# A change to a kernel

A Trainium2 kernel in Tile for eight cores. Each change is traced through the code before it is run; then its result is given, and at the end why.

## The inputs

From the reference program:

~~~python
D_MODEL = 1024
BATCH = 1
SEQ = 512
DEPTH = 2
GRID_W = 64
CTX_LEN = 256
EPS = 1e-6
N_MOD = 6
ATTN_HEADS = 8
ATTN_KV_HEADS = 2
HEAD_DIM = 64
AXIS_DIM = HEAD_DIM // 2
ROPE_THETA = 10000.0
Q_BLOCK = 128
SSM_HEADS = 8
SSM_HEAD_DIM = 64
SSM_D_INNER = SSM_HEADS * SSM_HEAD_DIM
SSM_GROUPS = 2
SSM_STATE = 64
SSM_CONV_W = 3
SSM_CHUNK = 128
SSM_CONV_DIM = SSM_D_INNER + 2 * SSM_GROUPS * SSM_STATE
Q_DIM = ATTN_HEADS * HEAD_DIM
KV_DIM = ATTN_KV_HEADS * HEAD_DIM
IDX_K = Q_DIM
IDX_V = IDX_K + KV_DIM
IDX_Z = IDX_V + KV_DIM
IDX_XBC = IDX_Z + SSM_D_INNER
IDX_DT = IDX_XBC + SSM_CONV_DIM
IN_PROJ_DIM = IDX_DT + 2 * SSM_HEADS
MIX_OUT_DIM = Q_DIM + SSM_D_INNER
SC_CONV_W = 3
FFN_HIDDEN = -(-(8 * D_MODEL) // (3 * 256)) * 256
N_EVEN = (DEPTH + 1) // 2
N_ODD = DEPTH // 2
kernel_name = "hybrid_gqa_ssd_shortconv_dit_block"
~~~

## The kernel

This version passes the check below. Parts that the changes do not touch are left out, as marked.

~~~python
# ... lines 1 to 3 stand in the diff
BF = mybir.dt.bfloat16
F32 = mybir.dt.float32
# ... lines 6 to 12 stand in the diff
SHARE = {
    "YOA": "wo", "YOB": "sco", "H2A": "Hl", "wgu1": "wa2", "wd1": "wa1", "scw": "W", "H3A": "H1A", "H3B": "H1B",
    "part0A": "pT", "slots0A": "wa0", "part0B": "rope", "slots0B": "sel",
    "part1A": "pT", "slots1A": "wa0", "part1B": "rope", "slots1B": "sel",
    "sgA": "rq", "sgB": "vds", "gbs": "qc1", "usA": "qg", "usB": "WG", "yoA": "qc2", "yoB": "rs", "MB": "tmp0",
    "hidA": "qsq", "hidB": "bxT", "x3A": "x0A", "x3B": "x0B",
}
def input_shard_spec():
    return {
# ... lines 22 to 32 left out
def rope_tables():
    t = np.arange(512)
    row, col = (t // 64).astype(np.float32), (t % 64).astype(np.float32)
    inv = (1.0 / (10000.0 ** (np.arange(0, 32, 2, dtype=np.float32) / np.float32(32)))).astype(np.float32)
    ang = np.concatenate([row[:, None] * inv, col[:, None] * inv], -1).astype(np.float32)
# ... lines 38 to 54 left out
def small_constants():
# ... lines 56 to 64 left out
    return np.concatenate([np.eye(128, dtype=np.float32), blk, rot] + masks, 1)
class InOrder:
    def __init__(self, tc, engine):
        self.tc, self.engine, self.strict = tc, engine, True
    def __getattr__(self, name):
        method = getattr(self.engine, name)
        def call(*args, **kwargs):
            ins = method(*args, **kwargs)
            return self.tc.keep_in_program_order(ins) if self.strict else ins
        return call
def kernel(tc, ins, outs):
    nc = tc.nc
    P = nc.gpsimd
    PE, V, S = InOrder(tc, nc.tensor), InOrder(tc, nc.vector), InOrder(tc, nc.scalar)
    PE.strict = False
    out = outs[0]
    np_bf = mybir.dt.np(BF)
    cst_d = nc.inline_tensor(np.ascontiguousarray(constants()), name="cst_table")
    sel_d = nc.inline_tensor(np.ascontiguousarray(row_selectors().astype(np_bf)), name="sel_table")
    rope_d = nc.inline_tensor(np.ascontiguousarray(rope_tables()), name="rope_table")
    csb_d = nc.inline_tensor(np.ascontiguousarray(small_constants().astype(np_bf)), name="csb_table")
# ... lines 86 to 94 stand in the diff
            return psa.tile([128, 512], F32, name="bank")
        def bankb():
            return psa.tile([128, 1024], BF, name="bank")
        def bank2():
            return psb.tile([128, 1024], F32, name="bank2")
        def table(name):
            S.preload_act_table_set(name)
        def warm(ps, n):
            for _ in range(n):
                tc.keep_in_program_order(PE.matmul(ps, onesb[:], warmb[:], start=True, stop=True))
        LOGEXP, SILU = "natural_log_exp_and_others", "silu_and_others"
        dma, dma2 = InOrder(tc, nc.sync).dma_start, S.dma_start
        def after(load, ins):
            tc.add_manual_dep(
                load.ins,
                ins.ins.name,
                mybir.DependencyInfo(mybir.DependencyClass.Sync, mybir.DependencyReason.DATA),
                reason="bulk load behind an exchange",
            )
        def gather(pieces, kind="repeat"):
            outs_ = [p[1] for p in pieces]
            with tc.collective(replica_groups=G8, shared_outs=outs_, sems=len(pieces)) as cc:
                for (make, o, i, pat), sem in zip(pieces, cc.sems):
                    if make is not None:
                        make()
                    inc = cc.remote_dma_broadcast_einops(o, i, remote_sem=sem, **{kind: pat})
                    cc.wait_inc(sem, inc, acquire=[o])
                return cc.last_trigger
        table(LOGEXP)
        wa0 = T([128, 2048], BF, "wa0")
        dma(out=wa0[:], in_=ins["ada_w"][0, :, 0:2048])
        cc2 = T([128, 2], BF, "cc2")
        dma2(out=cc2[:, 0:1], in_=ins["c"].rearrange("a p -> p a"))
        dma2(out=cc2[:, 1:2], in_=ins["c_ctx"].rearrange("(p a) -> p a", a=1))
# ... lines 129 to 131 left out
        dma(out=xr[64:96], in_=ins["ctx"][0])
        pid = nc.sync.partition_id()
        grp = pid // 4
        dma(out=xr[0:64], in_=ins["x"][0, bass.ds(pid * 64, 64), :])
        vec1 = T([128, 128], BF, "vec1")
        dma2(out=vec1[0:96], in_=ins["ada_b"].rearrange("l (r p) -> (l r) p", p=128))
        dma2(out=vec1[96:112], in_=ins["norm_mix"].rearrange("l (r p) -> (l r) p", p=128))
        dma2(out=vec1[112:128], in_=ins["norm_ffn"].rearrange("l (r p) -> (l r) p", p=128))
        wv = ins["hy_w_in"][0].rearrange("(k p) n -> p k n", p=128)
# ... lines 141 to 159 stand in the diff
        P.dma_start(out=vec2[32:40, 64:128], in_=ins["hy_ssm_norm"][0].rearrange("(r p) -> r p", p=64))
        bs = T([128, 8], BF, "bs")
        P.dma_start(out=bs[:, 0:2], in_=ins["hy_dt_bias"][0].rearrange("a b -> (a b)").partition_broadcast(128))
# ... lines 163 to 175 stand in the diff
        onesf = T([128, 128], F32, "onesf")
        V.memset(onesf[:], 1.0)
        warmb = T([128, 512], BF, "warmb")
        V.memset(warmb[:], 1.0)
        epst = T([128, 1], F32, "epst")
        V.memset(epst[:], EPS)
        def rsqrt(dst, src, n):
            S.activation(dst, src, AF.Ln, bias=epst[0 : dst.shape[0]], scale=1.0 / n)
            S.activation(dst, dst, AF.Exp, scale=-0.5)
        ce = T([128, 2], F32, "ce")
        S.activation(ce[:], cc2[:], AF.Exp, scale=-1.0)
        V.tensor_scalar_add(ce[:], ce[:], 1.0)
        V.reciprocal(ce[:], ce[:])
        cs = T([128, 2], BF, "cs")
        V.tensor_tensor(cs[:], cc2[:], ce[:], OP.mult)
        pa = bank()
        for j in range(16):
            PE.matmul(pa[:, 2 * j : 2 * j + 2], wa0[:, j * 128 : j * 128 + 128], cs[:], start=True, stop=True)
# ... lines 194 to 197 left out
        S.activation(junk[:], xr[:], AF.Square, accum_out=ssx[:])
        rsx = T([96, 1], F32, "rsx")
        rsqrt(rsx[:], ssx[:], 1024)
        dfull = T([96, 96], F32, "dfull")
        V.tensor_scalar(dfull[:], eyeb[0:96, 0:96], rsx[:], None, OP.mult)
# ... lines 203 to 206 left out
        after(w_first, gather([(None, MA[:], ma[:], "R p f -> S p R f")]))
        xn = bank2()
# ... lines 209 to 213 left out
        tp = bankb()
        PE.transpose(tp[:, 0:128], vec1[:], eyeb)
        V.tensor_copy(vT[:], tp[:, 0:128])
# ... lines 217 to 222 left out
        V.tensor_reduce(mo[:].rearrange("p m k w -> p (m k w)"), MA[:].rearrange("p r f -> p f r"), AX.X, OP.add)
        S1 = T([128, 8, 2], F32, "S1")
        B1 = T([128, 8, 2], F32, "B1")
        V.tensor_tensor(S1[:], mo[:, 1], b1[:].unsqueeze(2).to_broadcast([128, 8, 2]), OP.add)
        V.tensor_tensor(S1[:], S1[:], nmix[:, 0, :].unsqueeze(2).to_broadcast([128, 8, 2]), OP.mult)
        V.tensor_tensor(B1[:], mo[:, 0], adab[:, 0, 0, :].unsqueeze(2).to_broadcast([128, 8, 2]), OP.add)
# ... lines 229 to 232 left out
        def h0(k0, k1, w):
            a, b, Hd = ((0, 64, Hl), (64, 96, Hc))[w]
            def f():
                n = [128, k1 - k0, b - a]
                V.tensor_tensor(tmp0[:, k0:k1, a:b], xnv[:, k0:k1, a:b], S1[:, k0:k1, w : w + 1].to_broadcast(n), OP.mult)
                V.tensor_tensor(ho[:, k0:k1, a:b], tmp0[:, k0:k1, a:b], B1[:, k0:k1, w : w + 1].to_broadcast(n), OP.add)
            return f, Hd[:, k0:k1], ho[:, k0:k1, a:b], "R p k f -> S p k R f"
        trig0 = gather([h0(0, 2, 0), h0(0, 4, 1), h0(2, 4, 0), h0(4, 6, 0), h0(4, 8, 1), h0(6, 8, 0)])
        rope = T([128, 1024], F32, "rope")
        after(dma(out=rope[:], in_=rope_d[:]), trig0)
        cstt = T([128, 256], F32, "cstt")
        dma(out=cstt[:], in_=cst_d[:])
        sel = T([48, 15, 128], BF, "sel")
        dma(out=sel[:].rearrange("p r n -> p (r n)"), in_=sel_d[:])
        wa1 = T([128, 4096], BF, "wa1")
        wa2 = T([128, 6144], BF, "wa2")
        for j in range(2):
            dma(out=wa1[:, j * 2048 : j * 2048 + 2048], in_=ins["ada_w"][0, :, 2048 + j * 2048 : 4096 + j * 2048])
        for j in range(3):
            dma(out=wa2[:, j * 2048 : j * 2048 + 2048], in_=ins["ada_w"][1, :, j * 2048 : j * 2048 + 2048])
        wo = T([128, 8, 1024], BF, "wo")
        wgu, wd = [], []
        def load_up(l):
            wgu.append(T([128, 2, 8, 352], BF, f"wgu{l}"))
            first = dma(out=wgu[l][:, 0], in_=ins["ffn_w_gate"][l].rearrange("(k p) n -> p k n", p=128))
            dma(out=wgu[l][:, 1], in_=ins["ffn_w_up"][l].rearrange("(k p) n -> p k n", p=128))
            return first
        def load_down(l):
            wd.append(T([128, 3, 1024], BF, f"wd{l}"))
            first = dma(out=wd[l][:, 0:2, :], in_=ins["ffn_w_down"][l, 0:256].rearrange("(k p) n -> p k n", p=128))
            dma(out=wd[l][0:96, 2, :], in_=ins["ffn_w_down"][l, 256:352])
            return first
        dma(out=wo[0:64], in_=ins["hy_w_out"][0, 0:512].rearrange("(r p) n -> p r n", p=64))
        dma(out=wo[64:128], in_=ins["hy_w_out"][0, 512:1024].rearrange("(r p) n -> p r n", p=64))
        upf, lof = cstt[:, 0:128], cstt[:, 128:256]
        rcos, rsin = rope[:, 0:512], rope[:, 512:1024]
        xps = bank()
        xpv = xps[:].rearrange("p (k h t) -> p k h t", k=8, h=2)
        for k in range(8):
            PE.matmul(xps[:, k * 64 : k * 64 + 64], xr[0:64, k * 128 : k * 128 + 128], eyeb[0:64, 0:64], start=True, stop=True)
# ... lines 273 to 302 stand in the diff
        gu = T([128, 514], BF, "gu")
        for t, n in ((pl, 514), (pc, 258), (pz, 514), (gu, 514)):
            P.memset(t[:, 0:1], 0.0)
            P.memset(t[:, n - 1 : n], 0.0)
        qT = T([65, 512], BF, "qT")
        kT = T([65, 768], BF, "kT")
        P.memset(kT[64:65, :], 1.0)
        vb = T([128, 6, 128], BF, "vb")
        P.memset(vb[:, :, 64:128], 1.0)
        PE.strict = True
        qkp, vtp, bxl, czp = bank(), bank(), bank(), bank()
        nq, cx = bank2(), bank2()
        qkc, bxc = cx[:, 0:256], cx[:, 512:768]
        vtv = vtp[:, 0:396].rearrange("p (t n) -> p t n", t=6)
        lat = lambda k: Hl[:, k].rearrange("p r f -> p (r f)")
        ctx_ = lambda k: Hc[:, k].rearrange("p r f -> p (r f)")
        def in_qk(k):
            PE.matmul(qkp[:], W[:, k, 0:128], lat(k), start=(k == 0), stop=(k == 7))
            PE.matmul(qkc, W[:, k, 0:128], ctx_(k), start=(k == 0), stop=(k == 7))
        def in_v(k):
            for i in range(6):
                tok = lat(k)[:, i * 128 : i * 128 + 128] if i < 4 else ctx_(k)[:, (i - 4) * 128 : (i - 3) * 128]
                PE.matmul(vtv[:, i, :], tok, W[:, k, 128:194], start=(k == 0 and i == 0), stop=(k == 7), skip_group_check=True)
        def in_bx(k):
            PE.matmul(bxl[:], W[:, k, 194:322], lat(k), start=(k == 0), stop=(k == 7))
            PE.matmul(bxc, W[:, k, 194:322], ctx_(k), start=(k == 0), stop=(k == 7))
        def in_cz(k):
            PE.matmul(czp[:], W[:, k, 322:450], lat(k), start=(k == 0), stop=(k == 7))
        warm(qkp[:], NWARM)
        for k in range(2):
            in_qk(k)
# ... lines 334 to 339 stand in the diff
            in_v(k)
        qsq = T([128, 768], BF, "qsq")
        S.activation(qsq[:, 0:512], qkp[:], AF.Square)
        S.activation(qsq[:, 512:768], qkc, AF.Square)
        gq = v2[:, 19:20]
        qg = T([128, 768], BF, "qg")
        V.tensor_scalar(qg[:, 0:512], qkp[:], gq, None, OP.mult)
        V.tensor_scalar(qg[64:128, 512:768], qkc[64:128], gq[64:128], None, OP.mult)
        qc1 = T([128, 512], F32, "qc1")
        P.tensor_tensor(qc1[:], qg[:, 0:512], rcos, OP.mult)
        PE.matmul(nq[:, 0:512], blk, qsq[:, 0:512], start=True, stop=True)
        PE.matmul(nq[:, 512:768], blk, qsq[:, 512:768], start=True, stop=True)
        rot = bank()
        PE.matmul(rot[:], rotm, qg[:, 0:512], start=True, stop=True)
        dtr = T([128, 6, 2], F32, "dtr")
        V.tensor_tensor(dtr[:], vtv[:, :, 64:66], bs[:, 0:2].unsqueeze(1).to_broadcast([128, 6, 2]), OP.add)
        dta = T([128, 6, 2], F32, "dta")
        V.scalar_tensor_tensor(dta[:], dtr[:], -1.0, dtr[:], OP.mult, OP.max)
        V.tensor_copy(vb[:, :, 0:64], vtv[:, :, 0:64])
        rq = T([128, 768], F32, "rq")
        rsqrt(rq[:], nq[:, 0:768], 64)
        S.activation(dta[:], dta[:], AF.Exp, scale=-1.0)
        S.activation(dta[:], dta[:], AF.Ln, bias=onesf[:, 0:1])
        qc2 = T([128, 512], F32, "qc2")
        V.tensor_tensor(qc2[:], rot[:], rsin, OP.mult)
        V.tensor_tensor(qc2[:], qc2[:], qc1[:], OP.add)
        V.tensor_tensor(kT[0:64, 0:512], qc2[64:128], rq[64:128, 0:512], OP.mult)
        P.tensor_tensor(kT[0:64, 512:768], qg[64:128, 512:768], rq[64:128, 512:768], OP.mult)
        V.tensor_tensor(qT[0:64, :], qc2[0:64], rq[0:64, 0:512], OP.mult)
        nm = T([128, 4], F32, "nm")
        def rowmax(i):
            sp_ = bank2()
# ... lines 372 to 376 left out
        S.copy(pz[:, 1:513], czp[:])
# ... lines 378 to 381 left out
        da = T([128, 6, 2], F32, "da")
        V.scalar_tensor_tensor(dt[:], dtr[:], 0.0, dta[:], OP.max, OP.add)
        V.tensor_scalar(lnd[:], dt[:], 1e-18, None, OP.max)
        S.activation(lnd[:], lnd[:], AF.Ln)
        table(SILU)
        V.scalar_tensor_tensor(da[:], dt[:], -1.0, na[:].unsqueeze(1).to_broadcast([128, 6, 2]), OP.mult, OP.mult)
        rowmax(0)
        for k in range(6, 8):
            in_bx(k)
        zs = T([128, 512], F32, "zs")
        S.activation(zs[64:128], pz[64:128, 1:513], AF.Silu)
        S.copy(pl[:, 1:513], bxl[:])
        S.copy(pc[:, 1:257], bxc)
# ... lines 395 to 411 stand in the diff
        pk = T([128, 16], F32, "pk")
        V.tensor_copy(pk[:, 0:8].rearrange("p (d t) -> p d t", d=2), acol[:, 0:2, 0:4])
        V.tensor_scalar(pk[:, 8:16].rearrange("p (d t) -> p d t", d=2), adj[:, :, 0:4], -1.0, None, OP.mult)
        p48 = T([128, 3, 16], BF, "p48")
        for j in range(2):
            V.tensor_copy(p48[:, j, :], pk[:])
# ... lines 418 to 438 stand in the diff
        S.activation(xbl[:], yl[:], AF.Silu, bias=v2[:, 11:12])
        S.activation(xbc[:], yc, AF.Silu, bias=v2[:, 11:12])
# ... lines 441 to 450 stand in the diff
            PE.matmul(D[:], sel[:, d, :], rA[:].rearrange("p c n -> p (c n)"), start=False, stop=False)
# ... lines 452 to 457 stand in the diff
        decay(1, nbb)
        R = bank()
        PE.matmul(R[:], sel[:, 2, :], rA[:].rearrange("p c n -> p (c n)"), start=True, stop=True)
        ER = T([128, 512], BF, "ER")
        S.activation(ER[:], R[:], AF.Exp)
        tpm = psb.tile([128, 2048], BF, name="bank2")
        for i in range(4):
            PE.transpose(tpm[0:1, i * 128 : i * 128 + 128], nmb[:, i : i + 1], eyeb)
        V.tensor_copy(qT[64:65, :], tpm[0:1, 0:512])
        tpb = bankb()
        for i in range(6):
            src = xbl[:, i * 128 : i * 128 + 128] if i < 4 else xbc[:, (i - 4) * 128 : (i - 3) * 128]
            PE.transpose(tpb[:, i * 128 : i * 128 + 128], src, eyeb)
        bxT = T([128, 6, 128], BF, "bxT")
        V.tensor_copy(bxT[:], tpb[:, 0:768].rearrange("p (t n) -> p t n", t=6))
        opb = bank2()
        op_ = opb[:, 0:512]
        ssb = bank2()
# ... lines 476 to 478 left out
        def keys(j):
            sp_ = bank()
            PE.matmul(sp_[:], kT[:, j * 128 : j * 128 + 128], qT[:], start=True, stop=True)
            S.activation(pT[:, j, :], sp_[:], AF.Exp)
# ... lines 483 to 487 left out
        P.tensor_tensor(Wm[:], E[:, 0, :], E[:, 1, :], OP.add)
        xw = T([128, 6, 2, 64], BF, "xw")
        for d in range(2):
            V.tensor_tensor(xw[:, :, d, :], bxT[:, :, 64:128], wS[:, d, :].unsqueeze(2).to_broadcast([128, 6, 64]), OP.mult)
# ... lines 492 to 495 left out
        for i in range(5):
            PE.matmul(stv[0:64, i, :], bxT[:, FCH[i], 0:64], xw[:, FCH[i], 0, :], start=True, stop=True)
            PE.matmul(stv[64:128, i, :], bxT[:, BCH[i], 0:64], xw[:, BCH[i], 1, :], start=True, stop=True)
# ... lines 499 to 502 left out
        Cs = T([128, 512], BF, "Cs")
        for j in range(1, 5):
            V.scalar_tensor_tensor(Hs[:, j, :], Hs[:, j - 1, :], cd2[:, j : j + 1], stv[:, j, :], OP.mult, OP.add)
            P.tensor_copy(Hb[64:128, 4 - j, :], Hs[64:128, j, :])
            if j == 1:
                V.tensor_tensor(Cs[:], C2[:], ER[:], OP.mult)
            if j == 2:
                V.tensor_tensor(WG[:], gp, Wm[:], OP.mult)
# ... lines 511 to 524 stand in the diff
        keys(5)
        yp = bank()
        for c in range(4):
            cc_ = slice(c * 128, c * 128 + 128)
            PE.matmul(yp[64:128, cc_], bxT[:, c, 64:128], WG[:, cc_], start=True, stop=False)
            PE.matmul(yp[64:128, cc_], Hb[:, c, :], Cs[:, cc_], start=False, stop=True)
        values(4)
        values(5)
# ... lines 533 to 535 left out
        V.scalar_tensor_tensor(ysk[64:128], xbl[64:128], dsk[64:128], yp[64:128], OP.mult, OP.add)
        V.tensor_tensor(mixv[64:128], ysk[64:128], zs[64:128], OP.mult)
        rs = T([64, 512], F32, "rs")
        S.activation(rs[:], op_[64:128], AF.Ln)
        S.activation(rs[:], rs[:], AF.Exp, scale=-1.0)
        V.tensor_tensor(mixv[0:64], op_[0:64], rs[:], OP.mult)
        Mv = T([128, 80], F32, "Mv")
        V.tensor_reduce(Mv[:], MB[:].rearrange("p r f -> p f r"), AX.X, OP.add)
        V.tensor_tensor(Mv[:], Mv[:], vT[:, 16:96], OP.add)
        M0 = Mv[:, 0:32].rearrange("p (m k) -> p m k", m=4)
        M1 = Mv[:, 32:80].rearrange("p (m k) -> p m k", m=6)
        def scale_vec(name, sc, nrm):
            t = T([128, 8], F32, name)
            V.scalar_tensor_tensor(t[:], sc, 1.0, nrm, OP.add, OP.mult)
            return t[:]
        A0f = scale_vec("A0f", M0[:, 2, :], nffn[:, 0, :])
        A1m = scale_vec("A1m", M1[:, 1, :], nmix[:, 1, :])
        A1f = scale_vec("A1f", M1[:, 4, :], nffn[:, 1, :])
        mx = T([128, 8, 64], BF, "mx")
        mxy = T([128, 8, 64], BF, "mxy")
        mixs = mix[:].rearrange("p s h i -> p s (h i)")
        trig1 = gather(
            [
                (None, mxy[64:128], mixs[64:128], "R p S f -> S p R f"),
                (None, mx[0:64], mixs[0:64], "R p S f -> S p R f"),
            ],
            kind="rearrange",
        )
        after(load_up(0), trig1)
        load_down(0)
        sqm = T([128, 8, 64], BF, "sqm")
# ... lines 567 to 573 stand in the diff
            PE.matmul(gsv, onesb[64:128, 0:64], sqv[64:128, h], start=(h == 0), stop=(h == 3))
        gr = T([128, 2, 64], F32, "gr")
        rsqrt(gr[64:128], gsv, 256)
# ... lines 577 to 600 stand in the diff
            hsb = T([128, 8, 32], BF, "hsb" + "AB"[h])
            Hn = T([128, 8, 8, 32], BF, name + "AB"[h])
            def mk(k0, k1):
                def f():
                    V.tensor_tensor(xa[:, k0:k1], xa[:, k0:k1], r[:, k0:k1], OP.mult)
                    V.tensor_tensor(hsb[:, k0:k1], xa[:, k0:k1], bk(B)[:, k0:k1], OP.add)
# ... lines 607 to 615 stand in the diff
                for i, (a, b_) in enumerate(sz):
                    m = b_ - a
                    for w in range(2):
                        PE.matmul(gb[i][0:m, w * 256 : w * 256 + 256], wgu[l][:, w, k, a:b_], Hn[:, :, k, :], start=(k == 0 and w == 0), stop=(k == 7), skip_group_check=True)
            table(SILU)
            hid = T([128, 3, 256], BF, "hid" + "AB"[h])
            sg = T([128, 3, 256], F32, "sg" + "AB"[h])
            for i, (a, b_) in enumerate(sz):
                m = b_ - a
                S.activation(sg[0:m, i, :], gb[i][0:m, 0:256], AF.Silu)
# ... lines 626 to 743 stand in the diff
~~~

## The check

Each version is built for the chip and then run in the instruction-level simulator with its race detector on. The run must end, and the outputs must be finite and agree with the reference within bounds. A version can fail by a data race, a semaphore race, a deadlock, NaN or inf, wrong values, a read of memory that it has not written, or a refusal by the build. The simulator fills memory that was never written with NaN and refuses most reads of bytes that still belong to an earlier tile. Tile gives a tile its slot at its first write; tiles of one tag take their slots in the order in which the code first writes them, while other ready work may be reordered; a deadlock over slots is found when the kernel is built.

## Change 1, to the kernel above

~~~diff
--- before.py
+++ after.py
@@ -1,3 +1,4 @@
+from contextlib import ExitStack
 import numpy as np
 import concourse.bass as bass
 from concourse import mybir
@@ -6,7 +7,7 @@
 AF = mybir.ActivationFunctionType
 OP = mybir.AluOpType
 AX = mybir.AxisListType
-NWARM = 12
+NWARM = 9
 G8 = [list(range(8))]
 EPS = 1e-6
 ALL = ("core_a", "core_b", "hbm")
@@ -86,9 +87,11 @@
     oh_d = nc.inline_tensor(np.eye(8, dtype=np.float32), name="onehot_table")
     with (
         tc.sbuf_pool(name="sb", bufs=1) as sb,
-        tc.psum_pool(name="psa", bufs=4) as psa,
-        tc.psum_pool(name="psb", bufs=2) as psb,
+        ExitStack() as front,
+        ExitStack() as back,
     ):
+        psa = front.enter_context(tc.psum_pool(name="psa", bufs=4))
+        psb = front.enter_context(tc.psum_pool(name="psb", bufs=2))
         def T(shape, dt, name):
             return sb.tile(shape, dt, name=SHARE.get(name, name))
         def bank():
@@ -141,19 +144,10 @@
         W = T([128, 8, 450], BF, "W")
         dma(out=W[:, :, 0:64], in_=wv[:, :, bass.ds(pid * 64, 64)])
         dma(out=W[:, :, 64:128], in_=wv[:, :, bass.ds(grp * 64 + 512, 64)])
-        dma(out=W[:, :, 128:192], in_=wv[:, :, bass.ds(grp * 64 + 640, 64)])
+        cw = ins["hy_conv_w"][0]
+        cb = ins["hy_conv_b"]
         vec2 = T([40, 128], BF, "vec2")
         V.memset(vec2[:], 1.0)
-        cw = ins["hy_conv_w"][0]
-        cb = ins["hy_conv_b"]
-        dma(out=vec2[8:11, 0:64], in_=cw[:, bass.ds(grp * 64 + 512, 64)])
-        dma(out=vec2[8:11, 64:128], in_=cw[:, bass.ds(pid * 64, 64)])
-        dma(out=vec2[11:12, 0:64], in_=cb[:, bass.ds(grp * 64 + 512, 64)])
-        dma(out=vec2[11:12, 64:128], in_=cb[:, bass.ds(pid * 64, 64)])
-        dma(out=vec2[12:15, 0:64], in_=cw[:, bass.ds(grp * 64 + 640, 64)])
-        dma(out=vec2[15:16, 0:64], in_=cb[:, bass.ds(grp * 64 + 640, 64)])
-        dma(out=vec2[15:16, 64:128], in_=cb[:, bass.ds(grp * 64 + 640, 64)])
-        dma(out=vec2[16:19], in_=ins["sc_conv_w"][0][:, bass.ds(pid * 128, 128)])
         P.dma_start(out=vec2[0:8], in_=ins["final_norm"].rearrange("(r p) -> r p", p=128))
         P.dma_start(out=vec2[19:20, 0:64], in_=ins["hy_q_norm"][:, :])
         P.dma_start(out=vec2[19:20, 64:128], in_=ins["hy_k_norm"][:, :])
@@ -163,13 +157,24 @@
         P.dma_start(out=bs[:, 2:4], in_=ins["hy_a_log"][0].rearrange("a b -> (a b)").partition_broadcast(128))
         P.dma_start(out=bs[:, 4:5], in_=ins["hy_d_skip"][0].partition_broadcast(128))
         wdt = T([128, 8, 2, 8], BF, "wdt")
-        w_first = dma(out=wdt[:].rearrange("p k d h -> p k (d h)"), in_=wv[:, :, 2048:2064])
+        w_first = dma(out=W[:, :, 128:192], in_=wv[:, :, bass.ds(grp * 64 + 640, 64)])
+        dma(out=wdt[:].rearrange("p k d h -> p k (d h)"), in_=wv[:, :, 2048:2064])
         oh = T([128, 8], F32, "oh")
         dma(out=oh[:], in_=oh_d[bass.ds(pid, 1), :].rearrange("a b -> (a b)").partition_broadcast(128))
         dma(out=W[:, :, 194:258], in_=wv[:, :, bass.ds(grp * 64 + 1792, 64)])
         dma(out=W[:, :, 258:322], in_=wv[:, :, bass.ds(pid * 64 + 1280, 64)])
         dma(out=W[:, :, 322:386], in_=wv[:, :, bass.ds(grp * 64 + 1920, 64)])
         dma(out=W[:, :, 386:450], in_=wv[:, :, bass.ds(pid * 64 + 768, 64)])
+        dma(out=vec2[8:11, 0:64], in_=cw[:, bass.ds(grp * 64 + 512, 64)])
+        dma(out=vec2[8:11, 64:128], in_=cw[:, bass.ds(pid * 64, 64)])
+        dma(out=vec2[11:12, 0:64], in_=cb[:, bass.ds(grp * 64 + 512, 64)])
+        dma(out=vec2[11:12, 64:128], in_=cb[:, bass.ds(pid * 64, 64)])
+        dma(out=vec2[12:15, 0:64], in_=cw[:, bass.ds(grp * 64 + 640, 64)])
+        dma(out=vec2[15:16, 0:64], in_=cb[:, bass.ds(grp * 64 + 640, 64)])
+        dma(out=vec2[15:16, 64:128], in_=cb[:, bass.ds(grp * 64 + 640, 64)])
+        dma(out=vec2[16:19], in_=ins["sc_conv_w"][0][:, bass.ds(pid * 128, 128)])
+        fnb = T([32, 1024], BF, "fnb")
+        dma(out=fnb[:], in_=ins["final_norm"][:].partition_broadcast(32))
         eyeb, blk, rotm, nfb, nbb = (csbt[:, i * 128 : i * 128 + 128] for i in range(5))
         onesb = T([128, 128], BF, "onesb")
         V.memset(onesb[:], 1.0)
@@ -273,30 +278,11 @@
         x0 = [T([128, 8, 32], F32, "x0" + "AB"[h]) for h in range(2)]
         for h in range(2):
             S.copy(x0[h][:], xpv[:, :, h])
-        v2 = T([128, 40], F32, "v2")
-        tp = bankb()
-        PE.transpose(tp[:, 0:40], vec2[:], eyeb[0:40, 0:40])
-        V.tensor_copy(v2[:], tp[:, 0:40])
-        fnorm = v2[:, 0:8]
-        V.tensor_scalar(v2[0:64, 19:20], v2[0:64, 19:20], 0.125, None, OP.mult)
         wdm = T([128, 8, 2, 8], F32, "wdm")
         V.tensor_tensor(wdm[:], wdt[:], oh[:].unsqueeze(1).unsqueeze(1).to_broadcast([128, 8, 2, 8]), OP.mult)
         wds = T([128, 8, 2], F32, "wds")
         V.tensor_reduce(wds[:], wdm[:], AX.X, OP.add)
         V.tensor_copy(W[:, :, 192:194], wds[:])
-        def diags(name, np_, col, dup=1):
-            t = T([np_, 3, dup, np_], BF, name)
-            for j in range(3):
-                for w in range(dup):
-                    V.tensor_scalar(t[:, j, w, :], eyeb[0:np_, 0:np_], v2[0:np_, col + j : col + j + 1], None, OP.mult)
-            return t[:].rearrange("p j w n -> p j (w n)")
-        dgl = diags("dgl", 128, 8)
-        dgz = diags("dgz", 64, 12, 2)
-        dgs = diags("dgs", 128, 16)
-        na = T([128, 2], F32, "na")
-        S.activation(na[:], bs[:, 2:4], AF.Exp)
-        dsk = T([128, 1], F32, "dsk")
-        V.tensor_copy(dsk[:], bs[:, 4:5])
         pl = T([128, 514], BF, "pl")
         pc = T([128, 258], BF, "pc")
         pz = T([128, 514], BF, "pz")
@@ -334,6 +320,26 @@
             in_v(k)
             in_bx(k)
             in_cz(k)
+        v2 = T([128, 40], F32, "v2")
+        v2p = vtp[:, 420:460]
+        PE.matmul(v2p, vec2[:], eyeb[0:40, 0:40], start=False, stop=True, skip_group_check=True)
+        V.tensor_copy(v2[:], v2p)
+        eye = T([128, 128], F32, "eye")
+        P.tensor_copy(eye[:], eyeb)
+        V.tensor_scalar(v2[0:64, 19:20], v2[0:64, 19:20], 0.125, None, OP.mult)
+        def diags(name, np_, col, dup=1):
+            t = T([np_, 3, dup, np_], BF, name)
+            for j in range(3):
+                for w in range(dup):
+                    V.tensor_scalar(t[:, j, w, :], eyeb[0:np_, 0:np_], v2[0:np_, col + j : col + j + 1], None, OP.mult)
+            return t[:].rearrange("p j w n -> p j (w n)")
+        dgl = diags("dgl", 128, 8)
+        dgz = diags("dgz", 64, 12, 2)
+        dgs = diags("dgs", 128, 16)
+        na = T([128, 2], F32, "na")
+        S.activation(na[:], bs[:, 2:4], AF.Exp)
+        dsk = T([128, 1], F32, "dsk")
+        V.tensor_copy(dsk[:], bs[:, 4:5])
         for k in range(2, 8):
             in_qk(k)
         for k in range(2, 8):
@@ -395,17 +401,13 @@
         cvt = bank()
         yc = cvt[:, 0:256]
         cv = cvt[:, 400:424].rearrange("p (a t) -> p a t", a=4)
-        cv2 = cvt[:, 424:429]
         FCH, BCH = (4, 5, 0, 1, 2), (5, 4, 3, 2, 1)
+        daT = da[:].rearrange("p t d -> p d t")
         PE.matmul(cv[:, 0, :], upf, da[:, :, 0], start=True, stop=True)
         PE.matmul(cv[:, 1, :], lof, da[:, :, 1], start=True, stop=True)
-        PE.matmul(cv[:, 2, :], onesf[:], da[:, :, 0], start=True, stop=True)
-        PE.matmul(cv[:, 3, :], onesf[:], da[:, :, 1], start=True, stop=True)
-        for i in range(5):
-            PE.matmul(cv2[0:64, i : i + 1], onesf[:, 0:64], da[:, FCH[i], 0:1], start=True, stop=True)
-            PE.matmul(cv2[64:128, i : i + 1], onesf[:, 0:64], da[:, BCH[i], 1:2], start=True, stop=True)
-        ac = T([128, 29], F32, "ac")
-        V.tensor_copy(ac[:], cvt[:, 400:429])
+        PE.matmul(cv[:, 2:4, :], onesf[:], daT, start=True, stop=True)
+        ac = T([128, 24], F32, "ac")
+        V.tensor_copy(ac[:], cvt[:, 400:424])
         acol = ac[:, 0:24].rearrange("p (a t) -> p a t", a=4)
         adj = T([128, 2, 6], F32, "adj")
         V.tensor_tensor(adj[:], acol[:, 0:2, :], lnd[:].rearrange("p t d -> p d t"), OP.subtract)
@@ -418,21 +420,26 @@
             V.tensor_tensor(pk[:] if j == 0 else p48[:, 2, :], pk[:], p48[:, j, :], OP.subtract)
         wS = T([128, 2, 6], F32, "wS")
         V.tensor_tensor(wS[:], acol[:, 2:4, :], adj[:], OP.subtract)
+        cd2 = T([128, 5], F32, "cd2")
+        P.tensor_copy(cd2[0:64, 0:2], acol[0:64, 2, 4:6])
+        P.tensor_copy(cd2[0:64, 2:5], acol[0:64, 2, 0:3])
+        for i in range(5):
+            P.tensor_copy(cd2[64:128, i : i + 1], acol[64:128, 3, BCH[i] : BCH[i] + 1])
         rowmax(1)
         def conv(dg, src, ps, n, **kw):
             for j in range(3):
                 PE.matmul(ps, dg[:, j, :], src[:, j : j + n], start=(j == 0), stop=(j == 2), **kw)
         yl = bank()
         conv(dgl, pl, yl[:], 512)
-        conv(dgl, pc, yc, 256)
-        yz = bank()
-        conv(dgz, pz[0:64], yz[:], 512)
         t48 = bankb()
         PE.transpose(t48[0:48, 0:128], p48[:].rearrange("p a b -> p (a b)"), eyeb)
         r48 = T([48, 128], BF, "r48")
         V.tensor_copy(r48[:], t48[0:48, 0:128])
         rA = T([48, 4, 128], BF, "rA")
         V.tensor_tensor(rA[:], r48[:].unsqueeze(1).to_broadcast([48, 4, 128]), sel[:, 11:15, :], OP.mult)
+        conv(dgl, pc, yc, 256)
+        yz = bank()
+        conv(dgz, pz[0:64], yz[:], 512)
         xbl = T([128, 512], BF, "xbl")
         xbc = T([128, 256], BF, "xbc")
         C2 = T([128, 512], BF, "C2")
@@ -441,10 +448,15 @@
         S.activation(C2[:], yz[:], AF.Silu, bias=v2[:, 15:16])
         table(LOGEXP)
         rowmax(2)
+        pb_ = bank()
+        def ada(j0, j1):
+            for j in range(j0, j1):
+                wt = wa1[:, j * 128 : j * 128 + 128] if j < 32 else wa2[:, (j - 32) * 128 : (j - 31) * 128]
+                PE.matmul(pb_[:, j : j + 1], wt, cs[:, 0:1], start=True, stop=True)
+        ada(0, 40)
         E = T([128, 2, 512], BF, "E")
         S.activation(wS[:], wS[:], AF.Exp)
-        cd2 = T([128, 5], F32, "cd2")
-        S.activation(cd2[:], ac[:, 24:29], AF.Exp)
+        S.activation(cd2[:], cd2[:], AF.Exp)
         def decay(d, mk):
             D = bank()
             PE.matmul(D[:], eyeb, mk.unsqueeze(1).to_broadcast([128, 4, 128]), start=True, stop=False)
@@ -452,6 +464,11 @@
             PE.matmul(D[:], r48[:], sel[:, 3 + 4 * d : 7 + 4 * d, :].rearrange("p c n -> p (c n)"), start=False, stop=True)
             S.activation(E[:, d, :], D[:], AF.Exp)
         rowmax(3)
+        ada(40, 80)
+        mb = T([128, 80], F32, "mb")
+        S.copy(mb[:], pb_[:, 0:80])
+        MB = T([128, 8, 80], F32, "MB")
+        gather([(None, MB[:], mb[:], "R p f -> S p R f")])
         nmb = T([128, 4], BF, "nmb")
         V.tensor_copy(nmb[:], nm[:])
         decay(0, nfb)
@@ -511,14 +528,6 @@
         V.tensor_copy(Hb[0:64], Hs[0:64, 1:5, :])
         values(1)
         keys(3)
-        pb_ = bank()
-        for j in range(80):
-            wt = wa1[:, j * 128 : j * 128 + 128] if j < 32 else wa2[:, (j - 32) * 128 : (j - 31) * 128]
-            PE.matmul(pb_[:, j : j + 1], wt, cs[:, 0:1], start=True, stop=True)
-        mb = T([128, 80], F32, "mb")
-        S.copy(mb[:], pb_[:, 0:80])
-        MB = T([128, 8, 80], F32, "MB")
-        gather([(None, MB[:], mb[:], "R p f -> S p R f")])
         values(2)
         keys(4)
         values(3)
@@ -567,7 +576,12 @@
         S.activation(sqm[64:128], mxy[64:128], AF.Square)
         mxg = T([128, 8, 64], F32, "mxg")
         V.tensor_tensor(mxg[64:128], mxy[64:128], v2[64:128, 32:40].unsqueeze(2).to_broadcast([64, 8, 64]), OP.mult)
+        front.close()
+        psc = back.enter_context(tc.psum_pool(name="psc", bufs=8))
+        def bank():
+            return psc.tile([128, 512], F32, name="bank")
         gs = bank()
+        warm(gs[:], 5)
         sqv = sqm[:].rearrange("p (g h) t -> p h g t", g=2)
         gsv = gs[64:128, 0:128].rearrange("p (g t) -> p g t", g=2)
         for h in range(4):
@@ -577,24 +591,33 @@
         for g in range(2):
             V.tensor_tensor(mx[64:128, g * 4 : g * 4 + 4], mxg[64:128, g * 4 : g * 4 + 4], gr[64:128, g : g + 1, :].to_broadcast([64, 4, 64]), OP.mult)
         bk = lambda a: a.unsqueeze(2).to_broadcast([128, 8, 32])
-        def proj_res(wt, act, gate, res, name):
-            ps = bank()
-            for kf in range(8):
-                for r in range(8):
-                    PE.matmul(ps[:, kf * 64 : kf * 64 + 64], wt[:, r, kf * 128 : kf * 128 + 128], act[:, r, :], start=(r == 0), stop=(r == 7))
-            pv = ps[:].rearrange("p (k h t) -> p k h t", k=8, h=2)
+        def proj_res(wt, act, gate, res, name, fill):
+            ps = [bank(), bank()]
+            warm(ps[0][:], fill)
             xo = [T([128, 8, 32], F32, name + "AB"[h]) for h in range(2)]
-            for h in range(2):
-                V.tensor_tensor(xo[h][:], pv[:, :, h], bk(gate), OP.mult)
-                V.tensor_tensor(xo[h][:], xo[h][:], res[h][:], OP.add)
+            for j in range(2):
+                for kf in range(4 * j, 4 * j + 4):
+                    o = (kf - 4 * j) * 64
+                    for r in range(8):
+                        PE.matmul(ps[j][:, o : o + 64], wt[:, r, kf * 128 : kf * 128 + 128], act[:, r, :], start=(r == 0), stop=(r == 7))
+                pv = ps[j][:, 0:256].rearrange("p (k h t) -> p k h t", k=4, h=2)
+                jj = slice(4 * j, 4 * j + 4)
+                for h in range(2):
+                    V.tensor_tensor(xo[h][:, jj], pv[:, :, h], bk(gate)[:, jj], OP.mult)
+                    V.tensor_tensor(xo[h][:, jj], xo[h][:, jj], res[h][:, jj], OP.add)
             return xo
-        def norm_gather(xo, A, B, h, name, sp):
+        def norm_stats(xo, A, h, sp):
             xa = T([128, 8, 32], F32, "xa" + "AB"[h])
-            P.tensor_tensor(xa[:], xo[:], bk(A), OP.mult)
             sq_ = T([128, 8, 32], BF, "sq" + "AB"[h])
-            S.activation(sq_[:], xo[:], AF.Square)
-            for k in range(8):
-                PE.matmul(sp, onesb[:], sq_[:, k, :], start=(k == 0), stop=(k == 7))
+            for j in range(2):
+                jj = slice(4 * j, 4 * j + 4)
+                S.activation(sq_[:, jj], xo[:, jj], AF.Square)
+                P.tensor_tensor(xa[:, jj], xo[:, jj], bk(A)[:, jj], OP.mult)
+            def mm():
+                for k in range(8):
+                    PE.matmul(sp, onesb[:], sq_[:, k, :], start=(k == 0), stop=(k == 7))
+            return xa, mm
+        def norm_gather(xa, sp, B, h, name):
             rt = T([128, 32], F32, "rn" + "AB"[h])
             rsqrt(rt[:], sp, 1024)
             r = rt[:].unsqueeze(1).to_broadcast([128, 8, 32])
@@ -607,9 +630,19 @@
                 return f
             t = gather([(mk(4 * j, 4 * j + 4), Hn[:, :, 4 * j : 4 * j + 4, :], hsb[:, 4 * j : 4 * j + 4, :], "R p k f -> S p R k f") for j in range(2)])
             return Hn, t
+        def norm_both(x, A, B, name, fill):
+            got = []
+            for h in range(2):
+                sp = bank()
+                xa, mm = norm_stats(x[h], A, h, sp[:, 0:32])
+                warm(sp[:, 0:512], fill[h])
+                mm()
+                got.append(norm_gather(xa, sp[:, 0:32], B, h, name))
+            return got
         sz = [(0, 128), (128, 256), (256, 352)]
-        def ffn_up(l, Hn, h, hooks={}):
+        def ffn_up(l, Hn, h, hooks={}, fill=0):
             gb = [bank() for _ in range(3)]
+            warm(gb[0][:], fill)
             for k in range(8):
                 if k in hooks:
                     hooks[k]()
@@ -626,118 +659,133 @@
                 V.tensor_tensor(hid[0:m, i, :], gb[i][0:m, 256:512], sg[0:m, i, :], OP.mult)
             table(LOGEXP)
             return hid
-        def ffn_down(l, hid, h):
-            part = T([128, 2, 8, 4, 32], BF, f"part{l}" + "AB"[h])
-            slots = T([128, 2, 8, 128], BF, f"slots{l}" + "AB"[h])
+        def ffn_down(l, hid, h, gate):
+            part = T([128, 4, 8, 2, 32], BF, f"part{l}" + "AB"[h])
+            slots = T([128, 8, 4, 64], BF, f"slots{l}" + "AB"[h])
             def mk(j):
                 def f():
-                    ps = bank2()
-                    for kk in range(4):
-                        kf = 4 * j + kk
+                    ps = bank()
+                    for kk in range(2):
+                        kf = 2 * j + kk
                         for i, (a, b_) in enumerate(sz):
                             m = b_ - a
                             PE.matmul(ps[:, kk * 256 : kk * 256 + 256], wd[l][0:m, i, kf * 128 : kf * 128 + 128], hid[0:m, i, :], start=(i == 0), stop=(i == 2))
-                    for q, eng in ((0, S.copy), (1, V.tensor_copy)):
-                        src = ps[:].rearrange("p (k s f) -> p s k f", k=4, s=8)
-                        eng(part[:, j, 4 * q : 4 * q + 4], src[:, 4 * q : 4 * q + 4])
+                    if j % 2 == 0:
+                        g = gate[:, 2 * j : 2 * j + 2].unsqueeze(1).unsqueeze(3).to_broadcast([128, 8, 2, 32])
+                        V.tensor_tensor(part[:, j], ps[:].rearrange("p (k s f) -> p s k f", k=2, s=8), g, OP.mult)
+                    else:
+                        for kk in range(2):
+                            kf = 2 * j + kk
+                            S.activation(part[:, j, :, kk, :], ps[:, kk * 256 : kk * 256 + 256].rearrange("p (s f) -> p s f", s=8), AF.Copy, scale=gate[:, kf : kf + 1])
                 return f
-            t = gather([(mk(j), slots[:, j], part[:, j].rearrange("p s k f -> p s (k f)"), "R p S f -> S p R f") for j in range(2)], kind="rearrange")
+            t = gather([(mk(j), slots[:, :, j, :], part[:, j].rearrange("p s k f -> p s (k f)"), "R p S f -> S p R f") for j in range(4)], kind="rearrange")
             return slots, t
-        def ffn_sum(slots, gate, res, h, name, ps):
+        def ffn_sum(slots, res, h, name):
             xo = T([128, 8, 32], F32, name + "AB"[h])
-            for j in range(2):
-                for r in range(8):
-                    PE.matmul(ps[:, j * 128 : j * 128 + 128], eyeb, slots[:, j, r, :], start=(r == 0), stop=(r == 7))
-            for j in range(2):
-                jj = slice(4 * j, 4 * j + 4)
-                V.tensor_tensor(xo[:, jj], ps[:, j * 128 : j * 128 + 128].rearrange("p (k f) -> p k f", k=4), bk(gate)[:, jj], OP.mult)
-                V.tensor_tensor(xo[:, jj], xo[:, jj], res[:, jj], OP.add)
+            ps = bank()
+            for r in range(8):
+                PE.matmul(ps[:, 0:256], eyeb, slots[:, r].rearrange("p j f -> p (j f)"), start=(r == 0), stop=(r == 7))
+            pv = ps[:, 0:256].rearrange("p (k f) -> p k f", k=8)
+            for jj in (slice(0, 4), slice(4, 8)):
+                V.tensor_tensor(xo[:, jj], pv[:, jj], res[:, jj], OP.add)
             return xo
-        def ffn_pipeline(l, HA, HB, gate, res, finish):
-            got = {}
-            hidA = ffn_up(l, HA, 0)
-            sA, trig = ffn_down(l, hidA, 0)
-            if l == 0:
-                after(load_up(1), trig)
-            def sum_a():
-                got["ps"] = bank()
-                got["x"] = ffn_sum(sA, gate, res[0], 0, "x2" if l == 0 else "x4", got["ps"])
-            def finish_a():
-                got["h"] = finish(got["x"], 0, got["ps"][:, 256:512])
-            hidB = ffn_up(l, HB, 1, {5: sum_a, 7: finish_a} if l == 0 else {})
-            sB, _ = ffn_down(l, hidB, 1)
-            if l == 1:
-                sum_a()
-                finish_a()
-            def finish_b():
-                ps = bank()
-                x = ffn_sum(sB, gate, res[1], 1, "x2" if l == 0 else "x4", ps)
-                return x, finish(x, 1, ps[:, 256:512])
-            return got["x"], got["h"], finish_b
-        x1 = proj_res(wo, mx, M0[:, 0, :], x0, "x1")
-        HA, _ = norm_gather(x1[0], A0f, M0[:, 1, :], 0, "H1", bank()[:, 0:32])
-        HB, trig2 = norm_gather(x1[1], A0f, M0[:, 1, :], 1, "H1", bank()[:, 0:32])
+        x1 = proj_res(wo, mx, M0[:, 0, :], x0, "x1", 4)
+        (HA, _), (HB, trig2) = norm_both(x1, A0f, M0[:, 1, :], "H1", (3, 3))
         scw = T([128, 8, 3, 128], BF, "scw")
         scv = ins["sc_w_in"][0].rearrange("(k p) (m n) -> p k m n", p=128, m=3)
         for m in range(3):
             l_ = dma(out=scw[:, :, m, :], in_=scv[:, :, m, bass.ds(pid * 128, 128)])
             if m == 0:
                 after(l_, trig2)
-        fin0 = lambda x, h, ps: norm_gather(x, A1m, M1[:, 0, :], h, "H2", ps[:, 0:32])
         load_down(1)
-        x2A, (H2A, trig3), finish_b = ffn_pipeline(0, HA, HB, M0[:, 3, :], x1, fin0)
+        got = {}
+        def sum_0a():
+            x = got["x2A"] = ffn_sum(sA, x1[0], 0, "x2")
+            got["sp"] = bank()
+            got["xa"], got["mm"] = norm_stats(x, A1m, 0, got["sp"][:, 0:32])
+        hidA = ffn_up(0, HA, 0, fill=3)
+        sA, trig = ffn_down(0, hidA, 0, M0[:, 3, :])
+        after(load_up(1), trig)
+        hidB = ffn_up(0, HB, 1, {5: sum_0a, 7: lambda: got["mm"]()})
+        H2A, trig3 = norm_gather(got["xa"], got["sp"][:, 0:32], M1[:, 0, :], 0, "H2")
+        sB, _ = ffn_down(0, hidB, 1, M0[:, 3, :])
+        sco = T([128, 8, 1024], BF, "sco")
+        scov = ins["sc_w_out"][0].rearrange("(k p) n -> p k n", p=128)
+        after(dma(out=sco[:, 0:4], in_=scov[:, 0:4]), trig3)
         gbs = T([128, 512], F32, "gbs")
-        def sc_in(Hn, h):
-            ps = bank2()
-            reg = {2: ps[:, 0:256], 1: ps[:, 256:512], 0: ps[:, 512:768]}
+        def sc_in(Hn, h, fill):
+            pu, pv_ = bank(), bank()
+            warm(pu[:], fill)
+            reg = {2: pu[:, 0:256], 1: pv_[:, 0:256], 0: pv_[:, 256:512]}
             for k in range(8):
                 for m in (2, 1, 0):
-                    PE.matmul(reg[m], scw[:, k, m, :], Hn[:, :, k, :], start=(k == 0 and m != 1), stop=(k == 7), skip_group_check=True)
+                    PE.matmul(reg[m], scw[:, k, m, :], Hn[:, :, k, :], start=(k == 0 and m != 0), stop=(k == 7), skip_group_check=True)
             us = T([128, 256], F32, "us" + "AB"[h])
             S.copy(us[:], reg[2])
             half = lambda t: t.rearrange("p (s h i) -> p h s i", s=8, h=2)[:, h]
             flat = lambda t: t.rearrange("p (s i) -> p s i", s=8)
             V.tensor_tensor(half(gu[:, 1:513]), flat(reg[1]), flat(us[:]), OP.mult)
             S.copy(half(gbs[:]), flat(reg[0]))
-        sc_in(H2A, 0)
-        x2B, (H2B, trigh) = finish_b()
-        sco = T([128, 8, 1024], BF, "sco")
-        after(dma(out=sco[:], in_=ins["sc_w_out"][0].rearrange("(k p) n -> p k n", p=128)), trigh)
-        sc_in(H2B, 1)
+        sc_in(H2A, 0, 0)
+        x2B = ffn_sum(sB, x1[1], 1, "x2")
+        sp = bank()
+        xa, mm = norm_stats(x2B, A1m, 1, sp[:, 0:32])
+        warm(sp[:], 3)
+        mm()
+        H2B, trigh = norm_gather(xa, sp[:, 0:32], M1[:, 0, :], 1, "H2")
+        after(dma(out=sco[:, 4:8], in_=scov[:, 4:8]), trigh)
+        sc_in(H2B, 1, 8)
         cp = bank()
         conv(dgs, gu, cp[:], 512)
         yb = T([128, 8, 2, 32], BF, "yb")
         V.tensor_tensor(yb[:].rearrange("p s h i -> p (s h i)"), gbs[:], cp[:], OP.mult)
         my = T([128, 8, 64], BF, "my")
         gather([(None, my[:], yb[:].rearrange("p s h i -> p s (h i)"), "R p S f -> S p R f")], kind="rearrange")
-        x3 = proj_res(sco, my, M1[:, 2, :], [x2A, x2B], "x3")
-        HA, _ = norm_gather(x3[0], A1f, M1[:, 3, :], 0, "H3", bank()[:, 0:32])
-        HB, _ = norm_gather(x3[1], A1f, M1[:, 3, :], 1, "H3", bank()[:, 0:32])
-        def final(x4, h, sp):
-            xfb = T([128, 8, 32], BF, "hsb" + "AB"[h])
-            V.tensor_tensor(xfb[:], x4[:], bk(fnorm), OP.mult)
-            sq_ = T([128, 8, 32], BF, "sq" + "AB"[h])
-            S.activation(sq_[:], x4[:], AF.Square)
-            for k in range(8):
-                PE.matmul(sp[0:32, 0:1], sq_[:, k, :], onesb[:, 0:1], start=(k == 0), stop=(k == 7))
-            tpo = psb.tile([128, 2048], BF, name="bank2")
-            for k in range(8):
-                PE.transpose(tpo[0:32, k * 128 : k * 128 + 128], xfb[:, k, :], eyeb)
-            r4 = T([32, 1], F32, "r4" + "AB"[h])
-            rsqrt(r4[:], sp[0:32, 0:1], 1024)
-            yo = T([32, 1024], BF, "yo" + "AB"[h])
-            YO = T([32, 8, 1024], BF, "YO" + "AB"[h])
-            def mk(q):
-                def f():
-                    o, i = yo[:, q * 512 : q * 512 + 512], tpo[0:32, q * 512 : q * 512 + 512]
-                    if q == 0:
-                        S.activation(o, i, AF.Copy, scale=r4[:])
-                    else:
-                        V.tensor_scalar(o, i, r4[:], None, OP.mult)
-                return f
-            gather([(mk(q), YO[:, :, q * 512 : q * 512 + 512], yo[:, q * 512 : q * 512 + 512], "R p f -> S p R f") for q in range(2)])
-            ov = out[0].rearrange("(r h p) d -> h p r d", h=2, p=32)[h]
-            for q in range(2):
-                dma(out=ov[:, :, q * 512 : q * 512 + 512], in_=YO[:, :, q * 512 : q * 512 + 512])
-        _, _, finish_b = ffn_pipeline(1, HA, HB, M1[:, 5, :], x3, final)
-        finish_b()
+        x3 = proj_res(sco, my, M1[:, 2, :], [got["x2A"], x2B], "x3", 6)
+        (HA, _), (HB, _) = norm_both(x3, A1f, M1[:, 3, :], "H3", (3, 3))
+        def final_sum(h):
+            xf = [bank(), bank()]
+            ss = T([32, 2], F32, "ss" + "AB"[h])
+            sqj = T([32, 512], BF, "sqj" + "AB"[h])
+            def residual():
+                for k in range(8):
+                    PE.matmul(xf[k // 4][0:32, k % 4 * 128 : k % 4 * 128 + 128], x3[h][:, k, :], eye[:], start=(k % 4 == 0), stop=False, skip_group_check=True)
+            def total(slots):
+                for k in range(8):
+                    o = xf[k // 4][0:32, k % 4 * 128 : k % 4 * 128 + 128]
+                    for r in range(8):
+                        PE.matmul(o, slots[:, r, k // 2, k % 2 * 32 : k % 2 * 32 + 32], eyeb, start=False, stop=(r == 7), skip_group_check=True)
+                    if k % 4 == 3:
+                        S.activation(sqj[:], xf[k // 4][0:32], AF.Square, accum_out=ss[:, k // 4 : k // 4 + 1])
+                    if k == 3:
+                        V.tensor_scalar(ss[:, 0:1], ss[:, 0:1], 1.0 / 1024, EPS, OP.mult, OP.add)
+            def finish():
+                r4 = T([32, 1], F32, "r4" + "AB"[h])
+                S.activation(r4[:], ss[:, 1:2], AF.Ln, bias=ss[:, 0:1], scale=1.0 / 1024)
+                S.activation(r4[:], r4[:], AF.Exp, scale=-0.5)
+                yo = T([32, 1024], BF, "yo" + "AB"[h])
+                YO = T([32, 8, 1024], BF, "YO" + "AB"[h])
+                def mk(q):
+                    def f():
+                        c = slice(q * 512, q * 512 + 512)
+                        V.scalar_tensor_tensor(yo[:, c], xf[q][0:32], r4[:], fnb[:, c], OP.mult, OP.mult)
+                    return f
+                gather([(mk(q), YO[:, :, q * 512 : q * 512 + 512], yo[:, q * 512 : q * 512 + 512], "R p f -> S p R f") for q in range(2)])
+                ov = out[0].rearrange("(r h p) d -> h p r d", h=2, p=32)[h]
+                for q in range(2):
+                    dma(out=ov[:, :, q * 512 : q * 512 + 512], in_=YO[:, :, q * 512 : q * 512 + 512])
+            return residual, total, finish
+        hidA = ffn_up(1, HA, 0, fill=3)
+        sA, _ = ffn_down(1, hidA, 0, M1[:, 5, :])
+        fa = []
+        def final_a():
+            fa.extend(final_sum(0))
+            fa[0]()
+            fa[1](sA)
+        hidB = ffn_up(1, HB, 1, {5: final_a})
+        fa[2]()
+        sB, _ = ffn_down(1, hidB, 1, M1[:, 5, :])
+        residual, total, finish = final_sum(1)
+        residual()
+        total(sB)
+        finish()
~~~

### Trace

1. The hunks in order.
- Import of `ExitStack`; `NWARM` 12 to 9. `psa` (4 × 1 bank) and `psb` (2 × 2 banks) are entered on `front`; `back` is empty at first.
- Front loads: `W[:, :, 128:192]` becomes `w_first`; the `vec2` loads move behind the W loads; `fnb` [32,1024] is new.
- `v2`, `dgl/dgz/dgs`, `na`, `dsk` move into the projections; `v2p = vtp[:, 420:460]`; new `eye` F32.
- `cv2` removed; `cv[:, 2:4, :]` is one matmul; `cd2` comes from Pool copies; `yc` and `yz` convs go behind `t48`.
- `pb_`, `ada`, `mb`, `MB` and its gather move up to `rowmax(2)`/`rowmax(3)`.
- `front.close()`, then `psc` with 8 banks and a new `bank()`.
- `proj_res`, `norm_stats`/`norm_gather`/`norm_both`, `ffn_up` (`fill`), `ffn_down` (four pieces, gate included), `ffn_sum`, `sc_in`, `final_sum` are rewritten.

2. Front loads. Could `w_first` wait on a gather that itself needs a load queued behind it on sync? The MA gather rests on `wa0`, `cc2` and `cs`. Behind `w_first` stand `wdt`, `oh`, W columns, `vec2`, `fnb`. Their consumers `wdm`, `in_v` and `v2` come after that gather in the vector and PE order. The printed lines close no cycle; lines 203 to 206 are left out. `V.memset(vec2[:], 1.0)` still precedes every row load. `fnb` is bf16 over HWDGE, which cannot cast; bf16 `vec1` takes `norm_mix` over HWDGE likewise, and the spec that gives `final_norm`'s dtype is left out.

3. `v2p`. `PE.matmul(v2p, vec2[:], eyeb[0:40, 0:40], start=False, ...)` gives [128,40] from K=40. Does it add onto stale data? `in_v(0)` with i=0 has `start=True` on 128 partitions of that bank; the Trainium skill's PSUM page says such a matmul clears the bits of the whole 2 KiB bank. Only columns 0..395 are set afterwards, so columns 420..459 are overwritten. `PE.strict` is already True, so the order holds. Later `in_v(2..7)` do not start again, so the sums of `vtv` survive. `V.tensor_copy(v2[:], v2p)` reads the bank in mid-group; Tile orders it against the later PE writes of the same tensor. Vector waits for that matmul, and PE's `in_v(2)` waits for the copy: no cycle.

4. First readers of the moved names. `gq = v2[:, 19:20]` stands after the new block, and the 0.125 scaling precedes `qg` on strict vector order. `na` uses Exp while LOGEXP is still active, as `table(SILU)` comes later. `fnorm` had its only printed reader in the old `final`. Closed.

5. `cd2`. `daT` is [128,2,6] and the output is [128,2,6], giving `cv[:,2,t]` and `cv[:,3,t]` as the two former matmuls did. FCH=(4,5,0,1,2): columns 0:2 take chunks 4:6, columns 2:5 take 0:3. The backward half copies BCH[i] one at a time. `ac` is 24 wide, and no printed line reads column 24 or above any more. Pool reads `ac`, which is SBUF. The Exp in place follows through Tile's dependency.

6. Slots of `psa` around the move. After qkp, vtp, bxl, czp come rot, cvt, yl, t48, yz, pb_. At `yz`, cvt, yl and t48 are the others: exactly four. `pb_` needs one back: `r48` frees t48 ahead of it on vector, and the three Silu activations free the rest before `ada` in code order. None of those readers needs `ada`. From `pb_` to `mb` only `rowmax(3)` intervenes, and that uses `bank2`. Hence `decay(0)` finds slots. `ada(0,40)` uses wa1 blocks 0..31 and wa2 0..7; `ada(40,80)` uses wa2 8..47. All 80 columns are written before `S.copy(mb...)`. The loads of wa1 and wa2 wait on `trig0`, through sync order.

7. `MB` has the tag `tmp0`, whose user `h0` ended long before. Moving the gather changes its place identically on all cores. `Mv` reads MB later.

8. `front.close()`. Is an old PSUM tile touched afterwards? `op_` and `yp` are last read for `mixv`, before trig1. Later code calls neither `bank2`, `bankb` nor `psb`; the helper `bank` is looked up at call time and gives `psc`. 4 + 2×2 = 8 banks become 8. No overlap of open pools.

9. `proj_res`. kf=0..3 go to ps[0] at o=0,64,128,192; kf=4..7 to ps[1]. Each group ends before the next `start` in that bank, so clearing bits harms nothing. The view k=4,h=2,t=32 covers 256 columns. `warm` writes values that are started over.

10. `ffn_down`. `part` has 4·8·2·32 = 2048 elements, `slots` 8·4·64 = 2048: the sizes of before, so the shared tags fit. For j=0, kf=0,1; j=3, kf=6,7. Even j: gate [128,1,2,1] broadcast to [128,8,2,32], matching "p s k f". Odd j: Copy with a [128,1] fp32 scale on [128,8,32]. Each piece has its own semaphore and destination `slots[:, :, j, :]` of [128,8,64].

11. `ffn_sum` reads `slots[:, r]` as (j, kk, f), that is k=2j+kk by 32: 256 columns, viewed k=8. Gate is already in, and the sum over r is linear. Right.

12. Hooks. At k=5 of B's up projection, `ffn_sum` takes a bank and `sp` another; gb holds three: five of eight. At k=7 `mm` first writes `sp`, after ps. `norm_gather` follows `table(LOGEXP)`, so Ln and Exp find their set. `sA` at call time is layer 0's. The four banks of the following `ffn_down` rotate through finished readers. `xa` is written by Pool from SBUF operands and read on vector with Tile's wait.

13. `sc_in`. m=2 starts pu, m=1 starts pv_, m=0 comes after m=1 in the same bank and finds clear bits: overwrite at k=0, add after. Scalar and vector both read pv_; Tile serialises a same-bank pair within a tensor.

14. `final_sum`. `residual`: k=0 and k=4 start their banks; k=1..3 overwrite on clear bits. lhsT is x3 [128,32] F32 with `eye` F32: matched dtypes. `total` adds slots[:, r, k//2, k%2*32...], the layout of step 10. At k=3 bank 0 is complete and squared, at k=7 bank 1. `ss[:,0:1]` becomes ss0/1024+EPS and serves as the bias of Ln(ss1/1024 + bias): the right mean. The product has one PSUM input, `xf[q]`, with `r4` and `fnb` in SBUF at partition 0. Column k·128+p matches `fnb`. Banks held: two beside gb's three.

15. Tags. YOA is `wo`, YOB is `sco`; both were last read in `proj_res`. `yo` needs 2048 bytes in qc2 and rs, 2 KiB each. x3 stays live in x0's slots, with no later tenant. Growth is about 4.6 KiB (`fnb` 2048, `sqj` 2·1024, `eye` 512); the total cannot be formed because lines are left out.

16. Weighing. No printed line leads to a failure. The residue is the SBUF total and unseen lines. The riskiest access is `v2p` inside the open group of vtp, closed by `start=(k == 0 and i == 0)` and the disjoint columns. The forecast is that the version passes.

Verdict before the run: it passes the check (chance of passing: 82 in 100).

### Result

The version passed the check.

## Why change 1 passed

A near version deadlocked:

~~~text
concourse.bass_interp.DeadlockException: Deadlock detected!
Tile bank_363 (needed by I-364, InstMatmult from kernel.py::73) is waiting for a slot of tag 'bank' (without tag= or offset=, a tile's tag is its name) of pool 'psa' (bufs=4); all of that tag's slots are held by bank_313, bank_314, bank_315, bank_316.
If the tiles on a line above must be live at the same time, raise bufs= for their tag or give some of them another tag.
Core 0, ins I-365, InstTensorCopy from kernel.py::73 deadlocked waiting for instruction I-364, InstMatmult from kernel.py::73 to complete in instruction I-365
[cut]
~~~

From that version to this one:

~~~diff
--- before.py
+++ after.py
@@ -321,10 +321,8 @@
             in_bx(k)
             in_cz(k)
-        for k in range(2, 8):
-            in_qk(k)
         v2 = T([128, 40], F32, "v2")
-        tp = bankb()
-        PE.transpose(tp[:, 0:40], vec2[:], eyeb[0:40, 0:40])
-        V.tensor_copy(v2[:], tp[:, 0:40])
+        v2p = vtp[:, 420:460]
+        PE.matmul(v2p, vec2[:], eyeb[0:40, 0:40], start=False, stop=True, skip_group_check=True)
+        V.tensor_copy(v2[:], v2p)
         eye = T([128, 128], F32, "eye")
         P.tensor_copy(eye[:], eyeb)
@@ -343,4 +341,6 @@
         dsk = T([128, 1], F32, "dsk")
         V.tensor_copy(dsk[:], bs[:, 4:5])
+        for k in range(2, 8):
+            in_qk(k)
         for k in range(2, 8):
             in_v(k)
~~~

The easiest place to break was the slot count of tag `bank` in `psa` (`bufs=4`) where the `v2` block moved. `qkp, vtp, bxl, czp = bank(), bank(), bank(), bank()` takes all four slots, and all four are still being filled or are still unread there: `in_v(k)` and `in_bx(k)` for later k, and the readers such as `S.copy(pz[:, 1:513], czp[:])`, stand further down.

The near version wrote a fifth tile here, after `in_qk` for k from 2 to 7 had filled qkp: `tp = bankb()`, with `PE.transpose(tp[:, 0:40], ...)`. Its message names one tile waiting for a slot of tag 'bank' of pool 'psa' (bufs=4), with all slots held by four others. That those four are qkp, vtp, bxl and czp is likely; the message gives only their numbers. PE is in program order here, so the remaining matmuls into vtp and bxl stand behind the transpose, and so do the `nq` matmuls that scalar waits for before it copies czp. The tile qkp is full, but its reader `V.tensor_scalar(qg[:, 0:512], qkp[:], gq, None, OP.mult)` needs `v2`, which is made from the transpose.

The passing version takes no slot: `v2p = vtp[:, 420:460]`. Columns 420 to 459 lie beyond the 396 of `vtv`. `start=(k == 0 and i == 0)` has cleared the bank's written-bits, so `start=False` overwrites there and leaves the `vtv` sums alone, as the Trainium skill's PSUM page states. The deciding rule, four slots per tag, comes from the code and the message.

On a chip. No chip run of this version is shown, and a pass in the simulator leaves that open.

The trace in hindsight. Step 3 decided the values: cleared bits and disjoint columns make `v2p` sound. It did not say that a fifth `bank` tile there could get no slot; step 6 counts slots "around the move" of `pb_`, beginning its worry at `yz`, so the reason for borrowing `vtp` is missing.

False step 15: "Growth is about 4.6 KiB". `fnb` 2048, `sqj` 2·1024 and `eye` 512 make 4608 bytes, which is 4.5 KiB, before the small `ss` tiles, the shrunken `ac` and the two removed `x4` tiles (2·1024 bytes less).

Steps 2 and 15 rested partly on left-out lines: the dtype of `final_norm`, lines 203 to 206, and the SBUF total. The result settles that the build accepts the load and the space, and that the loads moved behind `w_first` close no cycle with the MA gather.

To carry over. When a PSUM result is moved into a stretch where every slot of its tag is held by an unfinished accumulation or an unread result, count the live tiles first; if it borrows columns of an open bank instead, check that they are disjoint and that one earlier start cleared that bank.
